# A change to a kernel

A Trainium2 kernel in Tile. Each change is traced through the code before it is run; then its result is given, and at the end why.

## The inputs

From the reference program:

~~~python
D_MODEL = 1024
BATCH = 1
SEQ = 256
DEPTH = 1
NSA_HEADS = 8
NSA_KV_GROUPS = 2
NSA_HPG = NSA_HEADS // NSA_KV_GROUPS
NSA_HEAD_DIM = 64
CMP_BLOCK = 32
CMP_STRIDE = 16
CMP_HIDDEN = 256
SLC_BLOCK = 64
SLC_COUNT = 16
WINDOW = 512
Q_BLOCK = 128
ROPE_THETA = 500000.0
ROPE_DIM = NSA_HEAD_DIM // 4
RET_HEADS = 4
RET_HEAD_DIM = 128
RET_CHUNK = 128
RET_ROT_BASE = 10000.0
MLP_HIDDEN = 4 * D_MODEL
NORM_EPS = 1e-6
NEG = -1e30
BIG = 1e30
NSA_Q_W = NSA_HEADS * NSA_HEAD_DIM
NSA_KV_W = NSA_KV_GROUPS * NSA_HEAD_DIM
RET_W = RET_HEADS * RET_HEAD_DIM
IN_SIZES = (NSA_Q_W, NSA_KV_W, NSA_KV_W, NSA_KV_W, NSA_KV_W, NSA_KV_W, NSA_KV_W, 3 * NSA_HEADS,
            RET_W, RET_W, RET_W, RET_W, D_MODEL, D_MODEL)
IN_WIDTH = sum(IN_SIZES)
MEM_LEN = 256
EPS = 1e-6
CHUNK = 64
SSD_D_INNER = D_MODEL
SSD_HEAD_DIM = 64
SSD_HEADS = SSD_D_INNER // SSD_HEAD_DIM
SSD_GROUPS = 2
SSD_STATE = 128
SSD_CONV = 4
SSD_CONV_CH = SSD_D_INNER + 2 * SSD_GROUPS * SSD_STATE
DT_MIN = 1e-3
def setup_inputs(seed=0):
    out = dict(first_inputs(seed))
    for name, value in second_inputs(seed + 1).items():
        if name != "x":
            out[name + "_2"] = value
    return out
def setup_inputs(seed=0):
    import zlib
    import numpy as np
    out = dict(_drawn_inputs(seed))
    spreads = {}
    factors = {'norm_mix': 2.808,
     'cmp_pos_k': 8.0,
     'cmp_pos_v': 2.811,
     'norm_mix_2': 2.838,
     'ssd_conv_b_2': 4.543,
     'ssd_norm_2': 5.445,
     'gla_b_a_2': 8.0,
     'gla_norm_2': 8.0,
     'norm_xattn_2': 8.0,
     'norm_mem_2': 8.0,
     'norm_ffn_2': 12.1,
     'norm_final_2': 8.011,
     'ssd_D_2': 8.0}
    for name, (base, spread) in spreads.items():
        noise = np.random.default_rng([zlib.crc32(name.encode()), seed]).standard_normal(out[name].shape)
        drawn = base * np.exp(spread * noise) if base else spread * noise
        out[name] = __import__('jax').numpy.asarray(drawn.astype(out[name].dtype))
    for name, factor in factors.items():
        out[name] = (out[name] * factor).astype(out[name].dtype)
    return out
~~~

## The kernel

This version passes the check below. Parts that the changes do not touch are left out, as marked.

~~~python
import math
from contextlib import ExitStack
from itertools import chain
import numpy as np
import ml_dtypes
import concourse.bass as bass
import concourse.bacc as bacc
import concourse.tile as tile
from concourse import mybir
from concourse.bass_utils import run_bass_kernel_spmd
F32 = mybir.dt.float32
F32R = mybir.dt.float32r
BF16 = mybir.dt.bfloat16
I32 = mybir.dt.int32
AF = mybir.ActivationFunctionType
OP = mybir.AluOpType
AX = mybir.AxisListType.X
P = 128
EPS = 1e-6
NEG = -1e30
NUNITS = 314
UNIT = 1024
WARM = 14
C_ID, C_TRI, C_RST, C_INV, C_MC, C_AV, C_I94, C_BM, C_SEL, C_N = 0, 128, 256, 512, 584, 614, 616, 646, 654, 670
A_PEK, A_PEV, A_CK2, A_CV2, A_N = 0, 16, 32, 288, 416
B_CONV, B_BA, B_DTB, B_AL, B_D, B_A2, B_N = 0, 60, 64, 80, 96, 112, 624
G_MIX, G_MLP, G_FIN, G_MIX2, G_XATT, G_MEM, G_FFN, G_FIN2, G_SSD, G_GLA, G_NUM = range(11)
BUFS = dict(
    raw=4, wh=8, wl=8, hh=5, hl=5, xr=2, g2=9, k2=14, gd=10, sc=24,
)
class Halves:
    def __init__(self, hi, lo):
        self.hi, self.lo = hi, lo
    def parts(self, k, ts=slice(None)):
        return self.hi[k // 4][:, k % 4, ts], self.lo[k // 4][:, k % 4, ts]
class Builder:
    def __init__(self, ctx, tc, d):
        self.tc, self.nc, self.d = tc, tc.nc, d
        self.pool = ctx.enter_context(tc.tile_pool(name="sb", bufs=1))
        self.psum = ctx.enter_context(tc.tile_pool(name="ps", bufs=1, space=bass.MemoryType.PSUM))
        self.n = 0
        self.keys = []
        self.have = {}
        self.stream = iter(())
    def T(self, tag, shape, dt=F32, bufs=None):
        self.n += 1
        return self.pool.tile(shape, dt, tag=tag, name=f"{tag}_{self.n}", bufs=bufs or BUFS.get(tag, 1))
    def S(self, n, tag="sc"):
        return self.T(tag, [P, n])
    def PS(self, tag="sm"):
        self.n += 1
        return self.psum.tile([P, 512], F32, tag=tag, name=f"{tag}_{self.n}", bufs={"acc": 4, "sm": 3, "po": 1}[tag])
    def pump(self, n=1):
        for _ in range(n):
            next(self.stream, None)
    def need(self, key):
        while key not in self.have:
            next(self.stream)
        return self.have.pop(key)
    def flush(self):
        for _ in self.stream:
            pass
    def load(self, w, c0, ncol, k, nk):
        nc = self.nc
        i = len(self.keys)
        self.keys.append((w, c0, ncol, k, nk))
        raw, wh, wl = self.T("raw", [P, UNIT]), self.T("wh", [P, UNIT], F32R), self.T("wl", [P, UNIT], F32R)
        m = nk * ncol
        nc.sync.dma_start(raw[:, :m], self.d["wbig"][i, :, :m])
        nc.scalar.copy(wh[:, :m], raw[:, :m])
        nc.vector.tensor_sub(wl[:, :m], raw[:, :m], wh[:, :m].bitcast(F32))
        cs = [slice(j * ncol, (j + 1) * ncol) for j in range(nk)]
        return [(wh[:, c], wl[:, c]) for c in cs]
    def units(self, w, c0, ncol, K, k0=0):
        n = UNIT // ncol
        return [x for k in range(k0, k0 + K, n) for x in self.load(w, c0, ncol, k, min(n, k0 + K - k))]
    def mm(self, out, lhsT, rhs, start, stop):
        self.nc.tensor.matmul(out, lhsT, rhs, start=start, stop=stop)
    def tr(self, out, src):
        n = src.shape[0]
        self.nc.tensor.transpose(out, src, self.ident[:n, :n])
    def split(self, hi, lo, src):
        return self.nc.scalar.copy(hi, src), self.nc.vector.tensor_sub(lo, src, hi.bitcast(F32))
    def tok_mm(self, o, src, ws, t):
        K = len(ws)
        for k, (wh, wl) in enumerate(ws):
            hi, lo = src.parts(k, slice(t * P, (t + 1) * P))
            self.mm(o, hi, wh, k == 0, False)
            self.mm(o, hi, wl, False, False)
            self.mm(o, lo, wh, False, k == K - 1)
    def gemm_tok(self, w, c0s, ncol, src, K=8, rest=None, mid=None, ahead=3, others=()):
        us, n = [], UNIT // ncol
        for c0 in c0s:
            us.append([])
            for k in range(0, K, n):
                with ExitStack() as order:
                    if rest and (c0 != c0s[0] or k >= ahead * n):
                        for x in self.first:
                            order.enter_context(self.tc.issue_after(x.ins))
                    us[-1] += self.load(w, c0, ncol, k, min(n, K - k))
                if c0 == c0s[0] and k // n in others:
                    others[k // n]()
        acc = [[self.PS("acc") for _ in range(2)] for _ in c0s]
        for t in range(2):
            if rest and t:
                rest()
            for g in range(len(c0s)):
                if mid and t and g == len(c0s) - 1:
                    mid(acc)
                self.tok_mm(acc[g][t][:, :ncol], src, us[g], t)
        return acc
    def s_tok(self, key, w, c0, ncol, src, done, K=8):
        acc = [self.PS("acc") for _ in range(2)]
        n = UNIT // ncol
        for k0 in range(0, K, n):
            ws = self.load(w, c0, ncol, k0, min(n, K - k0))
            for t in range(2):
                o = acc[t][:, :ncol]
                for j, (wh, wl) in enumerate(ws):
                    k = k0 + j
                    hi, lo = src.parts(k, slice(t * P, (t + 1) * P))
                    self.mm(o, hi, wh, k == 0, False)
                    self.mm(o, hi, wl, False, False)
                    self.mm(o, lo, wh, False, k == K - 1)
            if k0 + n < K:
                yield
        self.have[key] = done(acc)
        yield
    def s_feat(self, key, w, c0, src, done, K=8):
        acc = self.PS("acc")
        ws = self.units(w, c0, 256, K)
        self.feat_mm(acc, ws, src, 0)
        if K > 4:
            yield
        self.feat_mm(acc, ws, src, 1)
        self.have[key] = done(acc)
        yield
    def feat_mm(self, acc, ws, src, f):
        K = len(ws)
        o, fs = acc[:, f * 256:(f + 1) * 256], slice(f * P, (f + 1) * P)
        for k, (wh, wl) in enumerate(ws):
            hi, lo = src.parts(k)
            self.mm(o, wh[:, fs], hi, k == 0, False)
            self.mm(o, wh[:, fs], lo, False, False)
            self.mm(o, wl[:, fs], hi, False, k == K - 1)
    def gemm_feat(self, w, c0, src, K=8, tag="acc"):
        ws = self.units(w, c0, 256, K)
        acc = self.PS(tag)
        for f in range(2):
            self.feat_mm(acc, ws, src, f)
        return acc
    def gain(self, i, eng=None):
        g = [self.T("k2", [P, 512]) for _ in range(2)]
        for q in range(2):
            (eng or self.nc.gpsimd).dma_start(g[q], self.d["gains"][i:i + 1, q * 512:(q + 1) * 512].broadcast_to((P, 512)))
        return g
    def rstd(self, ssq, n, count, scale=1.0, eps=None):
        r = self.S(n)
        self.nc.vector.tensor_scalar(r, ssq, scale / count, scale * EPS if eps is None else eps * EPS, op0=OP.mult, op1=OP.add)
        return self.rsqrt(r, n)
    def rsqrt(self, r, n):
        r2 = self.S(n)
        self.nc.gpsimd.tensor_tensor(r2, r, self.mhalf[:, :n], op=OP.pow)
        return r2
    def norm_scale(self, src, junk):
        ssq = self.S(2)
        for q in range(2):
            self.nc.scalar.activation(junk[q], src[q], AF.Square, scale=1.0 / 32, accum_out=ssq[:, q:q + 1])
        r = self.S(1)
        self.nc.vector.tensor_scalar(r, ssq[:, 0:1], ssq[:, 1:2], EPS, op0=OP.add, op1=OP.add)
        return self.rsqrt(r, 1)
    def norm_rows(self, src, g, out=None):
        two = lambda x: x if isinstance(x, list) else [x[:, 0:512], x[:, 512:1024]]
        src = two(src)
        hn = [self.T("g2", [P, 512]) for _ in range(2)]
        r = self.norm_scale(src, hn)
        for q in range(2):
            self.nc.vector.scalar_tensor_tensor(hn[q] if out is None else two(out)[q], src[q], r, g[q], op0=OP.mult, op1=OP.mult)
        return hn
    def norm_T(self, src, g, t, dst):
        rows = self.norm_rows(src, g)
        def turn():
            for q, x in enumerate(rows):
                self.to_T(x, t, dst, 4, q)
        return turn
    def norm_next(self, i, change):
        g = self.gain(i)
        hT = self.newT()
        turns = []
        def then(t):
            turns.append(self.norm_T(self.xr[t], g, t, hT))
            if t == 0:
                turns[0]()
                self.first = self.mark
        change(then)
        return hT, turns[1]
    def newT(self, n=2):
        return Halves([self.T("hh", [P, 4, 256], F32R) for _ in range(n)], [self.T("hl", [P, 4, 256], F32R) for _ in range(n)])
    def to_T(self, rows, t, dst, n=8, b0=0):
        for k0 in range(0, n, 4):
            ps = self.PS()
            for j in range(4):
                self.tr(ps[:, j * P:(j + 1) * P], rows[:, (k0 + j) * P:(k0 + j + 1) * P])
            v = ps.rearrange("p (a b) -> p a b", a=4)
            ts = slice(t * P, (t + 1) * P)
            self.mark = self.split(dst.hi[b0 + k0 // 4][:, :, ts], dst.lo[b0 + k0 // 4][:, :, ts], v)
    def tanh_half(self, out, src):
        self.nc.scalar.activation(out, src, AF.Tanh, scale=0.5)
    def start(self):
# ... lines 210 to 217 left out
        for _ in range(WARM):
            self.mm(ps, zero[:, :P], zero, True, True)
        self.xr = [self.T("xr", [P, 1024]) for _ in range(2)]
        rows = [self.T("k2", [1, 512]) for _ in range(2)]
        for q, eng in enumerate((nc.sync, nc.scalar)):
            eng.dma_start(self.xr[0][:, q * 512:(q + 1) * 512], d["x"][0:P, q * 512:(q + 1) * 512])
            nc.gpsimd.dma_start(rows[q], d["gains"][G_MIX:G_MIX + 1, q * 512:(q + 1) * 512])
        self.cst = self.T("cst", [P, C_N])
# ... lines 226 to 235 left out
        self.ones = self.T("ones", [P, P], F32R)
        nc.scalar.copy(self.ones, ones)
    def first_norm(self, t, dst):
        nc = self.nc
        src = [self.xr[t][:, q * 512:(q + 1) * 512] for q in range(2)]
        hn = [self.T("g2", [P, 512]) for _ in range(2)]
        ssq = self.S(2)
        nc.scalar.activation(hn[0], src[0], AF.Square, scale=1.0 / 32, accum_out=ssq[:, 0:1])
# ... lines 244 to 250 left out
    def rope_tables(self):
        nc = self.nc
        pf = self.S(2)
        nc.vector.tensor_copy(pf, self.posi)
        inv = self.cst[:, C_INV:C_INV + 72]
        ang, k, r, a = [self.T("k2", [P, 2, 72]) for _ in range(4)]
        for t in range(2):
            nc.vector.tensor_scalar(ang[:, t], inv, pf[:, t:t + 1], None, op0=OP.mult)
        magic = 12582912.0
        nc.vector.tensor_scalar(k, ang, 1.0 / (2 * math.pi), magic, op0=OP.mult, op1=OP.add)
        nc.vector.tensor_scalar(k, k, magic, None, op0=OP.subtract)
        c1 = 6.28125
        c2 = 0.0019350051879882812
        c3 = 2 * math.pi - c1 - c2
        nc.vector.scalar_tensor_tensor(r, k, -c1, ang, op0=OP.mult, op1=OP.add)
        nc.vector.scalar_tensor_tensor(r, k, -c2, r, op0=OP.mult, op1=OP.add)
        nc.vector.scalar_tensor_tensor(r, k, -c3, r, op0=OP.mult, op1=OP.add)
        lim = 3.1415925
        nc.vector.tensor_scalar(r, r, lim, -lim, op0=OP.min, op1=OP.max)
        nc.scalar.activation(a, r, AF.Abs)
        hp = self.S(1)
        nc.vector.memset(hp, math.pi / 2)
        self.C = self.T("ropec", [P, 2, 2, 72])
        self.Sn = self.T("ropes", [P, 2, 2, 72])
        for h in range(2):
            nc.scalar.activation(self.C[:, :, h], a, AF.Sin, bias=hp, scale=-1.0)
            nc.scalar.activation(self.Sn[:, :, h], r, AF.Sin, scale=-1.0 if h == 0 else 1.0)
    def rope(self, out, x, t, nh, f0, nf, tmp):
        nc = self.nc
        shape = (P, nh, 2, nf)
        c = self.C[:, t, None, :, f0:f0 + nf].broadcast_to(shape)
        s = self.Sn[:, t, None, :, f0:f0 + nf].broadcast_to(shape)
        t1, t2 = tmp
        nc.vector.tensor_tensor(t1, x, c, op=OP.mult)
        nc.vector.tensor_tensor(t2[:, :, 0], x[:, :, 1], s[:, :, 0], op=OP.mult)
        nc.vector.tensor_tensor(t2[:, :, 1], x[:, :, 0], s[:, :, 1], op=OP.mult)
        nc.vector.tensor_tensor(out, t1, t2, op=OP.add)
    def rope16(self, rows, t, nh):
        v = rows.rearrange("p (h e) -> p h e", e=64)[:, :, 0:16].rearrange("p h (a b) -> p h a b", a=2)
        tmp = [self.T("rtmp", [P, nh, 2, 8], bufs=2) for _ in range(2)]
        self.rope(v, v, t, nh, 0, 8, tmp)
    def compress(self, src, pe, w1, w2v, is_v):
# ... lines 293 to 309 left out
        for q in range(4):
            for j, (wh, wl) in enumerate(self.load(w1, 0, 256, 4 * q, 4)):
                x = xs[q][:, j]
                self.mm(ph[:, :256], x, wh, q + j == 0, False)
                self.mm(ph[:, :256], x, wl, False, q + j == 6)
            self.pump()
        hs = self.T("k2", [P, 256])
        nc.scalar.copy(hs, ph[:, :256])
        pt = self.PS()
        for m in range(2):
# ... lines 320 to 345 left out
        vs = self.T("rtmp", [P, 2, 64], F32R, bufs=2)
        nc.scalar.copy(vs, v)
        nc.vector.tensor_sub(vs[64:96], v[64:96], vs[64:96].bitcast(F32))
        return vs
    def heads_T(self, kv, n, outs):
        kr = kv.rearrange("p (h e) -> p h e", e=64)
        for i in range(0, n, 4):
            m = min(4, n - i)
            dup = self.T("k2", [P, 4, 2, 64])
            self.nc.vector.tensor_copy(dup[:, :m], kr[:, i:i + m, None, :].broadcast_to((P, m, 2, 64)))
            for j in range(m):
                self.tr(outs[i // 4][:, j * P:(j + 1) * P], dup[:, j].rearrange("p a e -> p (a e)"))
    def rope_T(self, acc):
        xT = [self.T("g2", [P, 2, 256]) for _ in range(2)]
        for t in range(2):
            o = self.T("k2", [P, 4, 2, 64])
# ... lines 362 to 367 left out
            for i in range(2):
                self.nc.scalar.copy(xT[i][:, :, t * P:(t + 1) * P], ps[:, i * 256:(i + 1) * 256].rearrange("p (a b) -> p a b", a=2))
        return xT
    def keep(self, acc):
        out = []
        for t in range(2):
            x = self.T("g2", [P, 512])
            self.nc.scalar.copy(x, acc[t])
            out.append(x)
        return out
    def silu2(self, acc, mul=None):
        out = []
        for t in range(2):
            x = self.T("g2", [P, 512])
            self.tanh_half(x, acc[t])
            self.nc.vector.scalar_tensor_tensor(x, x, 1.0, acc[t], op0=OP.add, op1=OP.mult)
            if mul is not None:
                self.nc.gpsimd.tensor_tensor(x, x, mul, op=OP.mult)
            out.append(x)
        return out
    def gate_done(self, acc):
        x = self.T("g2", [P, 512])
        self.tanh_half(x, acc)
        return x
    def s_prod(self, gate, yT, w, K):
        def done(acc, i):
            m = self.have.pop(f"{gate}{i}")
            self.nc.vector.scalar_tensor_tensor(m, m, 1.0, acc, op0=OP.add, op1=OP.mult)
            return m
        for i in range(4):
            yield from self.s_feat(f"m{i}", w, i * 256, yT, lambda acc, i=i: done(acc, i), K)
    def stream1(self, hT):
        w = "w_in"
        yield from self.s_tok("rq", w, 1304, 512, hT, self.rope_T)
        yield from self.s_tok("rk", w, 1816, 512, hT, self.rope_T)
        yield from self.s_tok("rv", w, 2328, 512, hT, self.keep)
        yield from self.s_tok("rg", w, 2840, 512, hT, self.silu2)
        for i in range(8):
            yield from self.s_feat(f"{'ab'[i // 4]}{i % 4}", w, 3352 + i * 256, hT, self.gate_done)
    def nsa(self, hT, rest):
        nc, d = self.nc, self.d
        pa = self.T("par", [P, B_N])
        def second():
            nc.sync.dma_start(self.xr[1], d["x"][P:2 * P])
        def small():
            for x, y in ((self.cst[:, P:], d["cst"][:, P:]), (self.cb, d["cb"]), (self.cm, d["cm"]), (self.posi, d["pos"]), (pa[:, :A_N], d["para"])):
                nc.sync.dma_start(x, y)
        akv, aq = self.gemm_tok("w_in", (0, 512), 512, hT, rest=rest, ahead=1, others={1: second, 3: small})
        self.rope_tables()
        kcT, vcT = [self.T("gd", [P, 2, 256]) for _ in range(2)]
        V = [[self.T("gd", [P, 2, 3, 64], F32R) for _ in range(2)] for _ in range(2)]
        def keep_v(t, br, src):
            hi, lo = V[t]
            if br == 0:
                for x in V[t]:
                    nc.vector.tensor_scalar(x[:, :, 1], self.ones.bitcast(F32)[:, None, 0:64].broadcast_to((P, 2, 64)), 0.0, None, op0=OP.mult)
            self.split(hi[:, br, 0::2], lo[:, br, 0::2], src.rearrange("p (g e) -> p g e", g=2))
        Q = [self.T("gd", [P, 2, 256], F32R) for _ in range(4)]
        khi, klo = [self.T(tag, [P, 4, 256], F32R) for tag in ("hh", "hl")]
        gt = self.T("gates", [P, 2, 8, 3])
        kvs, qs = [], []
        for t in range(2):
            kvs.append(self.T("k2", [P, 384]))
            nc.scalar.copy(kvs[t], akv[t][:, :384])
            keep_v(t, 0, akv[t][:, 384:])
            qs.append(self.T("k2", [P, 512]))
            nc.scalar.activation(qs[t], aq[t], AF.Copy, scale=0.125)
        acc, = self.gemm_tok("w_in", (1024,), 280, hT)
        self.stream = self.stream1(hT)
        for t in range(2):
            ts = slice(t * P, (t + 1) * P)
            kv, q = kvs[t], qs[t]
            self.rope16(kv[:, 0:256], t, 4)
            ps, ps2 = self.PS(), self.PS()
            self.heads_T(kv, 6, (ps, ps2))
            v = ps.rearrange("p (h b) -> p h b", h=4)
            v2 = ps2.rearrange("p (h b) -> p h b", h=4)
            self.split(khi[:, 0:2, ts], klo[:, 0:2, ts], v[:, 2:4])
            for dst, s in ((kcT, v), (vcT, v2)):
                nc.vector.tensor_copy(dst[0:64, :, ts], s[0:64, 0:2])
                if t == 0:
                    nc.scalar.copy(dst[64:128, :, 0:127], s[64:128, 0:2, 1:128])
                else:
                    nc.scalar.copy(dst[64:128, :, 127:255], s[64:128, 0:2])
            self.rope16(q, t, 8)
            qps = (self.PS(), self.PS())
            self.heads_T(q, 8, qps)
            for i in range(4):
                pv = qps[i // 2][:, (i % 2) * 256:(i % 2 + 1) * 256].rearrange("p (a b) -> p a b", a=2)
                nc.scalar.copy(Q[i][:, :, ts], pv)
                low = Q[i][64:128, :, ts]
                nc.vector.tensor_sub(low, pv[64:128], low.bitcast(F32))
            self.pump()
        for t in range(2):
# ... lines 462 to 464 left out
            kv = self.T("k2", [P, P])
            nc.scalar.copy(kv, acc[t][:, 0:P])
            keep_v(t, 1, acc[t][:, P:256])
            self.rope16(kv, t, 2)
            ps = self.PS()
            self.heads_T(kv, 2, (ps,))
            ts = slice(t * P, (t + 1) * P)
            self.split(khi[:, 2:4, ts], klo[:, 2:4, ts], ps[:, 0:256].rearrange("p (a b) -> p a b", a=2))
        kcm = self.compress(kcT, pa[:, A_PEK:A_PEK + 16], "ck1", pa[:, A_CK2:A_CK2 + 256].rearrange("p (m e) -> p m e", m=2), False)
        vbd = self.compress(vcT, pa[:, A_PEV:A_PEV + 16], "cv1", pa[:, A_CV2:A_CV2 + 128].rearrange("p (m e) -> p m e", m=2), True)
        pcT = []
        for t in range(2):
            ps = self.PS()
            for h in range(8):
                self.mm(ps[:, h * 30:(h + 1) * 30], Q[h // 2][:, h % 2, t * P:(t + 1) * P], kcm[:, h // 4].rearrange("p i c -> p (i c)"), True, True)
            sc = self.T("cbt", [P, 8, 15], bufs=2)
            pv = ps[:, :240].rearrange("p (h i c) -> p h i c", h=8, i=2)
            nc.vector.tensor_tensor(sc, pv[:, :, 0], self.cst[:, None, C_MC + 15 * t:C_MC + 15 * (t + 1)].broadcast_to((P, 8, 15)), op=OP.add)
            nc.vector.tensor_tensor(sc, pv[:, :, 1], sc, op=OP.add)
            m = self.S(8)
            nc.vector.tensor_reduce(m, sc, axis=AX, op=OP.max)
            nc.vector.tensor_tensor(sc, sc, m[:, :, None].broadcast_to((P, 8, 15)), op=OP.subtract)
            nc.scalar.activation(sc, sc, AF.Exp)
            sm = self.S(8)
            nc.vector.tensor_reduce(sm, sc, axis=AX, op=OP.add)
            rc = self.S(8)
            nc.vector.reciprocal(rc, sm)
# ... lines 492 to 495 left out
            for g in range(2):
                hs = slice(4 * g, 4 * g + 4)
                nc.vector.tensor_tensor(s3[:, :, 0:3, 15 * g:15 * g + 15], sc[:, hs, None, :].broadcast_to((P, 4, 3, 15)),
                                        f[:, hs, None, None].broadcast_to((P, 4, 3, 15)), op=OP.mult)
            pt = self.PS()
            for r in range(4):
                self.tr(pt[:, r * P:(r + 1) * P], s3[:, r].rearrange("p a b -> p (a b)"))
            x = self.T("gd", [P, 4, P], F32R)
            pv = pt.rearrange("p (a b) -> p a b", a=4)
            nc.scalar.copy(x, pv)
            nc.vector.tensor_sub(x[32:64], pv[32:64], x[32:64].bitcast(F32))
            pcT.append(x)
            self.pump()
        return (Q, khi, klo, V), gt, pcT, vbd
    def nsa_rest(self, kv_, gt, pcT, vbd):
# ... lines 511 to 549 left out
        def values(m, t, i, parts, po):
            o = po[:, :256]
            for n, ((br, kb), (eh, el)) in enumerate(parts):
                vh, vl = [y[:, br].rearrange("p a e -> p (a e)")[:, 64 * i:64 * i + P] for y in V[kb]]
                self.mm(o, vh, eh, i == 0 and n == 0, False)
                self.mm(o, vh, el, False, False)
                self.mm(o, vl, eh, False, False)
            if i:
                ts = slice(t * P, (t + 1) * P)
                self.mm(o, vbd.rearrange("p a e -> p (a e)"), pcT[t][:, 2 * m:2 * m + 2], False, True)
                b = slice(2 * m, 2 * m + 2)
                self.split(nT.hi[0][:, b, ts], nT.lo[0][:, b, ts], o.rearrange("p (a b) -> p a b", a=2))
        blocks = [(m, t, i) for m in range(2) for t in range(2) for i in range(2)]
        es, parts, po = {}, {}, None
        for n in range(10):
            if n < 8:
                es[n] = []
                for c in range(2):
                    es[n].append(scores(*blocks[n], c))
                    self.pump()
            else:
                self.pump()
            if 0 < n < 9:
# ... lines 573 to 581 left out
    def retention(self):
# ... lines 583 to 598 left out
        for t in range(2):
            po = self.PS()
            for h in range(4):
                hs = slice(h * P, (h + 1) * P)
                if t == 0:
                    self.mm(po[:, hs], sT[h][:, 0:P], v[0][:, hs], True, True)
                else:
                    self.mm(po[:, hs], sT[h][:, P:256], v[0][:, hs], True, False)
                    self.mm(po[:, hs], sT[h][:, 256:384], v[1][:, hs], False, True)
# ... lines 608 to 613 left out
            for h in range(4):
                hs = slice(h * P, (h + 1) * P)
                nc.vector.scalar_tensor_tensor(o[:, hs], po[:, hs], r[:, h:h + 1], rg[t][:, hs], op0=OP.mult, op1=OP.mult)
            self.pump(2)
            self.to_T(o, t, rT, 4)
        return rT
    def block1(self):
        nc = self.nc
        hT = self.newT()
        self.first_norm(0, hT)
        self.first = self.mark
        def rest():
            with ExitStack() as order:
                for x in self.first:
                    order.enter_context(self.tc.issue_after(x.ins))
                self.first_norm(1, hT)
        side = self.nsa(hT, rest)
        rT = self.retention()
        self.stream = chain(self.stream, self.s_prod("b", rT, "pb", 4))
        nT = self.nsa_rest(*side)
        mix = self.gated("ba", hT, rT, None, 4, nT, "pa", 4)
        hT, rest = self.norm_next(G_MLP, lambda f: self.residual("w_out", mix, f))
        down = self.Down(self, "w_down", 16)
        ups = self.gemm_tok("w_up", (0, 512), 512, hT, rest=rest)
        rows = [[], []]
        for t in range(2):
# ... lines 640 to 644 left out
        for i in range(4, 16):
            up = self.gemm_feat("w_up", i * 256, hT, tag="sm")
            if i == 4:
                for k in range(2):
                    down.rows(k, rows[k], 1.0)
            else:
                down.go(2 if i < 8 else 1)
            r = self.T("k2", [P, 512])
            nc.scalar.activation(r, up, AF.Relu)
# ... lines 654 to 656 left out
        def last(f):
            def then(t):
                self.norm_rows(self.xr[t], g, self.xr[t])
                f(t)
            down.finish(then)
        return self.norm_next(G_MIX2, last)
    class Down:
        def __init__(self, b, w, n):
            self.b, self.w, self.n, self.late, self.acc, self.due = b, w, n, [], None, []
        def split(self, r, scale, hi, lo):
            nc = self.b.nc
            if scale == 1.0:
                self.b.split(hi, lo, r)
            else:
                nc.scalar.activation(hi, r, AF.Copy, scale=scale)
                nc.vector.scalar_tensor_tensor(lo, r, scale, hi.bitcast(F32), op0=OP.mult, op1=OP.subtract)
        def new(self):
            return [self.b.T(tag, [P, 2, 256], F32R) for tag in ("gd", "k2")]
        def rows(self, i, rows, scale):
            us = [self.new() for _ in range(2)]
            for t in range(2):
                ps = self.b.PS(("sm", "po")[t])
                for j in range(4):
                    self.b.tr(ps[:, j * P:(j + 1) * P], rows[t][:, j * P:(j + 1) * P])
                for j in range(2):
                    hi, lo = us[j]
                    ts = slice(t * P, (t + 1) * P)
                    self.split(ps[:, j * 256:(j + 1) * 256].rearrange("p (a b) -> p a b", a=2), scale, hi[:, :, ts], lo[:, :, ts])
            self.due += [(2 * i + j, *us[j]) for j in range(2)]
        def feat(self, i, r, scale):
            hi, lo = self.new()
            self.split(r.rearrange("p (a b) -> p a b", a=2), scale, hi, lo)
            self.due.append((i, hi, lo))
        def go(self, n=1):
            for _ in range(min(n, len(self.due))):
                self.mm(*self.due.pop(0))
        def mm(self, i, hi, lo):
            if self.acc is None:
                self.acc = [[self.b.PS("acc") for _ in range(2)] for _ in range(2)]
            ws = self.b.units(self.w, 0, 1024, 2, 2 * i)
            def part(t, f):
                ts, fs, o = slice(t * P, (t + 1) * P), slice(f * 512, (f + 1) * 512), self.acc[t][f]
                for k, (wh, wl) in enumerate(ws):
                    kk = 2 * i + k
                    self.b.mm(o, hi[:, k, ts], wh[:, fs], kk == 0, False)
                    self.b.mm(o, hi[:, k, ts], wl[:, fs], False, False)
                    self.b.mm(o, lo[:, k, ts], wh[:, fs], False, kk == 2 * self.n - 1)
            if i < self.n - 4:
                for t in range(2):
                    for f in range(2):
                        part(t, f)
            else:
                self.late.append(part)
        def finish(self, then):
            b = self.b
            while self.due:
                self.go()
            for t, f in ((0, 0), (0, 1), (1, 0), (1, 1)):
                for part in self.late:
                    part(t, f)
                x = b.xr[t][:, f * 512:(f + 1) * 512]
                b.nc.vector.tensor_tensor(x, self.acc[t][f], x, op=OP.add)
                if f:
                    then(t)
    def gated(self, gates, hT, aT, wa, Ka, bT, wb, Kb):
        nc = self.nc
        self.flush()
        m1, tb = [[self.need(f"{g}{i}") for i in range(4)] for g in ("m" if wa is None else gates[0], gates[1])]
        def prod(yT, w, K):
            for c0 in range(0, 1024, 256):
                yield self.gemm_feat(w, c0, yT, K)
        for i, pp in enumerate(prod(aT, wa, Ka) if wa else ()):
            m = m1[i]
            nc.vector.scalar_tensor_tensor(m, m, 1.0, pp, op0=OP.add, op1=OP.mult)
        mix = self.newT()
        for i, pp in enumerate(prod(bT, wb, Kb)):
            t, m = tb[i], m1[i]
            nc.vector.scalar_tensor_tensor(t, t, 1.0, pp, op0=OP.add, op1=OP.mult)
            nc.vector.tensor_tensor(t, t, m, op=OP.add)
            tv = t.rearrange("p (a b) -> p a b", a=2)
            b = slice(2 * (i % 2), 2 * (i % 2) + 2)
            hi, lo = mix.hi[i // 2][:, b], mix.lo[i // 2][:, b]
            nc.scalar.activation(hi, tv, AF.Copy, scale=0.5)
            nc.vector.scalar_tensor_tensor(lo, tv, 0.5, hi.bitcast(F32), op0=OP.mult, op1=OP.subtract)
        return mix
    def residual(self, w, src, then):
        def add(acc, t=0):
            for f in range(2):
                x = self.xr[t][:, f * 512:(f + 1) * 512]
                self.nc.vector.tensor_tensor(x, acc[f][t], x, op=OP.add)
            then(t)
        add(self.gemm_tok(w, (0, 512), 512, src, mid=add), 1)
    def dt_gate(self, hT, pb):
        nc = self.nc
        ps = self.PS()
        ws = self.load("w_dta", 0, P, 0, 8)
        for k, (wh, wl) in enumerate(ws):
            hi, lo = hT.parts(k)
            self.mm(ps[:, :256], wh, hi, k == 0, False)
            self.mm(ps[:, :256], wh, lo, False, False)
            self.mm(ps[:, :256], wl, hi, False, k == 7)
        xT = self.T("k2", [P, 256])
        nc.scalar.copy(xT, ps[:, :256])
        a1T = self.T("ropes", [P, 256], F32R)
        nc.scalar.copy(a1T, ps[:, :256])
        nc.vector.tensor_sub(a1T[32:64], ps[32:64, :256], a1T[32:64].bitcast(F32))
        x = self.PS()
# ... lines 764 to 781 left out
        A = self.T("dtA", [P, 16])
# ... lines 783 to 792 left out
        for t in range(2):
# ... lines 794 to 796 left out
            if t == 1:
                nc.scalar.activation(ecs, ps[:, 0:16], AF.Exp)
            else:
                self.mm(ps[:, 16:32], self.ones.bitcast(F32), a[:, 0], True, True)
                nc.vector.tensor_tensor(eds, ps[:, 16:32], ncs[:, 0], op=OP.add)
# ... lines 802 to 806 left out
        pv = ps[:, :256].rearrange("p (t n) -> p t n", t=2)
        nc.scalar.copy(csT, pv)
        nc.vector.tensor_sub(csT[32:48], pv[32:48], csT[32:48].bitcast(F32))
        dh = self.T("dth", [P, 16])
# ... lines 811 to 813 left out
        return dt, dh, csT, ncs, ecs, eds, a1T
    def z_gate(self, hT, rest):
        nc = self.nc
        acc = self.gemm_tok("w_in2", (1536, 2048), 512, hT, rest=rest)
        z = [[self.T("g2", [P, 512]) for _ in range(2)] for _ in range(2)]
        for t in range(2):
            for g in range(2):
                self.tanh_half(z[t][g], acc[g][t])
                nc.vector.scalar_tensor_tensor(z[t][g], z[t][g], 1.0, acc[g][t], op0=OP.add, op1=OP.mult)
        return z
# ... lines 824 to 838 left out
        def q_done(i, acc):
            q = dec[i][0]
            self.nc.vector.scalar_tensor_tensor(q, acc.rearrange("p (f n) -> p f n", f=2), 128.0 ** -0.5, q, op0=OP.mult, op1=OP.mult)
            return True
        def k_done(i, acc):
            for x in dec[i][1:3]:
                self.nc.vector.tensor_tensor(x, acc.rearrange("p (f n) -> p f n", f=2), x, op=OP.mult)
            return True
# ... lines 847 to 862 left out
    def ssd(self, hT, pb, dts, z, dec):
        nc = self.nc
        dt, dh, csT, ncs, ecs, eds, a1T = dts
        BT, CT = [self.conv(pb, i, self.gemm_feat("w_in2", i * 256, hT)) for i in (4, 5)]
# ... lines 867 to 875 left out
        X, Y, st, cbts, Ls, py = {}, {}, {}, {}, {}, {}
        def prepare(g):
            hs = slice(8 * g, 8 * g + 8)
            xc = [self.need(f"c{2 * g + i}") for i in range(2)]
            for t in range(2):
# ... lines 881 to 892 left out
            st[g] = self.T("k2", [P, 512])
            nc.scalar.copy(st[g], ps)
        def decays(g, t, q):
            ts = slice(t * P, (t + 1) * P)
            if q == 0:
                pc = self.PS()
# ... lines 899 to 903 left out
            L = self.T("k2", [P, 4, P])
# ... lines 905 to 913 left out
        def products(g, t, q):
            ts = slice(t * P, (t + 1) * P)
            hs = slice(8 * g, 8 * g + 8)
            if q == 0:
                py[g, t] = self.PS("po")
            L = Ls.pop((g, t, q))
# ... lines 920 to 955 left out
    def gla_decays(self, pb, a1T):
        nc = self.nc
        ch = lambda x: x.rearrange("p h (c n) -> p (h c) n", n=64)
        us, es, ks = [[self.T("gd", [P, 2, 256]) for _ in range(2)] for _ in range(3)]
        w2 = pb[:, B_A2:B_A2 + 512]
        a2 = self.T("gd", [P, 512], F32R)
        nc.scalar.copy(a2, w2)
        nc.vector.tensor_sub(a2[64:96], w2[64:96], a2[64:96].bitcast(F32))
        for i, (u, e) in enumerate(zip(us, es)):
            ps = self.PS("acc")
            for f in range(2):
# ... lines 967 to 971 left out
        with self.tc.issue_after(last.ins):
            for e in es:
                nc.scalar.activation(e, e, AF.Ln, bias=1.0)
        for u, e in zip(us, es):
            nc.vector.scalar_tensor_tensor(u, u, 0.0, e, op0=OP.min, op1=OP.subtract)
            for f in range(2):
                nc.vector.tensor_tensor_scan(e[:, f], self.rst, u[:, f], 0.0, op0=OP.mult, op1=OP.add)
        res = []
        for i, (u, e, k) in enumerate(zip(us, es, ks)):
            nc.vector.tensor_tensor(ch(k), ch(e)[:, :, 63:64].broadcast_to((P, 8, 64)), ch(e), op=OP.subtract)
            nc.scalar.activation(k, k, AF.Exp, scale=1.0 / 16)
# ... lines 983 to 988 left out
    def gla(self, dec_):
        nc = self.nc
        yT = self.newT()
        late = []
        c0, c1 = slice(0, 64), slice(64, 128)
        half = lambda ps: ps[:, :256].rearrange("p (a b) -> p a b", a=2)
        for i in range(2):
# ... lines 996 to 998 left out
            for t in range(2):
                A = self.T("k2", [P, 2, P])
# ... lines 1001 to 1003 left out
                for f in range(2):
                    for key, kc, qc in ((kt, c0, c0), (kh, c0, c1), (kt, c1, c1)):
                        self.mm(pv[kc, f, qc], key[:, f, t * P:(t + 1) * P][:, kc], qt[:, f, t * P:(t + 1) * P][:, qc], True, True)
                nc.scalar.copy(A[c0, :, c1], pv[c0, :, c1])
                for c in (c0, c1):
                    nc.vector.copy_predicated(A[c, :, c], self.cm[c, None, :].broadcast_to((64, 2, 64)), pv[c, :, c])
                att.append(A)
            self.pump()
            ks, qs = [self.T("k2", [P, 2, P]) for _ in range(2)]
            for f in range(2):
                nc.vector.tensor_scalar(ks[:, f, c0], kh[:, f, c0], dec[:, 4 * f + 1:4 * f + 2], None, op0=OP.mult)
                nc.vector.tensor_scalar(qs[:, f, c1], qt[:, f, 192:256], dec[:, 4 * f + 2:4 * f + 3], None, op0=OP.mult)
            nc.gpsimd.tensor_copy(ks[:, :, c1], kh[:, :, c1])
            nc.gpsimd.tensor_copy(qs[:, :, c0], qt[:, :, 128:192])
            ps = self.PS()
            for f in range(2):
                self.tr(ps[:, f * P:(f + 1) * P], ks[:, f])
            khr = self.T("k2", [P, 2, P])
            nc.scalar.copy(khr, half(ps))
            self.pump()
            ps = self.PS()
            for f in range(2):
                self.mm(ps[:, f * 256:(f + 1) * 256], khr[:, f], v[0][:, f * 256:(f + 1) * 256], True, True)
            st = self.T("k2", [P, 2, 256])
            nc.scalar.copy(st, ps.rearrange("p (a b) -> p a b", a=2))
            self.pump()
            for t in range(2):
                po = self.PS()
                for f in range(2):
                    fs = slice(f * 256, (f + 1) * 256)
                    self.mm(po[:, fs], att[t][:, f], v[t][:, fs], True, t == 0)
                    if t:
# ... lines 1036 to 1042 left out
                for f in range(2):
                    fs = slice(f * 256, (f + 1) * 256)
                    nc.vector.scalar_tensor_tensor(o[:, fs], po[:, fs], r[:, f:f + 1], r_[t][:, fs], op0=OP.mult, op1=OP.mult)
                self.pump()
# ... lines 1047 to 1052 left out
    def memory(self):
        g = self.gain(G_MEM)
        mT = self.newT()
        for t in range(2):
            m = [self.T("k2", [P, 512]) for _ in range(2)]
            for q in range(2):
                self.nc.gpsimd.dma_start(m[q], self.d["mem"][t * P:(t + 1) * P, q * 512:(q + 1) * 512])
            self.norm_T(m, g, t, mT)()
        return mT
    def stream3(self, mT):
        for f in range(2):
            yield from self.s_tok(f"xv{f}", "w_xkv", 1024 + f * 512, 512, mT, lambda acc: [self.parts_of(a) for a in acc])
    def parts_of(self, src, scale=1.0, tags=("g2", "gd")):
        hi, lo = [self.T(tag, [P, 512], F32R) for tag in tags]
        if scale == 1.0:
            self.split(hi, lo, src)
        else:
            self.nc.scalar.activation(hi, src, AF.Copy, scale=scale)
            self.nc.vector.scalar_tensor_tensor(lo, src, scale, hi.bitcast(F32), op0=OP.mult, op1=OP.subtract)
        return hi, lo
    def mm3(self, out, a, b, ca, cb, start, stop):
        self.mm(out, a[0][:, ca], b[0][:, cb], start, False)
        self.mm(out, a[0][:, ca], b[1][:, cb], False, False)
        self.mm(out, a[1][:, ca], b[0][:, cb], False, stop)
    def xattn(self, hT, rest, mT):
        nc = self.nc
        kT = []
        for i in range(4):
            kT.append(self.parts_of(self.gemm_feat("w_xkv", i * 256, mT)))
            if i == 1:
                rest()
        qT = [self.parts_of(self.gemm_feat("w_xq", i * 256, hT), 1.0 / 16, ("k2", "k2")) for i in range(4)]
        self.stream = self.stream3(mT)
        es, pT = [], []
        def scores(h):
            ps = self.PS()
            for t in range(2):
                for k in range(2):
                    q0 = k * 256 + t * P
                    self.mm3(ps[:, t * 256:(t + 1) * 256], qT[h], kT[h], slice(q0, q0 + P), slice(k * 256, (k + 1) * 256), k == 0, k == 1)
            m = self.S(2)
            nc.vector.tensor_reduce(m, ps.rearrange("p (a b) -> p a b", a=2), axis=AX, op=OP.max, negate=True)
# ... lines 1095 to 1103 left out
        def turn(h):
            pt = self.PS()
            for kb in range(2):
                for t in range(2):
                    self.tr(pt[:, (2 * kb + t) * P:(2 * kb + t + 1) * P], es[h][:, t, kb * P:(kb + 1) * P])
            pT.append(self.parts_of(pt, 1.0, ("k2", "k2")))
# ... lines 1110 to 1117 left out
        for h in range(4):
            po = self.PS()
            for f in range(2):
                for kb in range(2):
                    c = h * 256 + f * P
                    self.mm3(po[:, f * 256:(f + 1) * 256], v[c // 512][kb], pT[h], slice(c % 512, c % 512 + P), slice(kb * 256, (kb + 1) * 256), kb == 0, kb == 1)
            b = slice(2 * (h % 2), 2 * (h % 2) + 2)
            self.split(oT.hi[h // 2][:, b], oT.lo[h // 2][:, b], po.rearrange("p (a b) -> p a b", a=2))
        return self.norm_next(G_FFN, lambda f: self.residual("w_xo", oT, f))
    def ffn(self, hT, rest, then):
        nc = self.nc
        down = self.Down(self, "w_ffo", 11)
# ... lines 1130 to 1149 left out
        down.finish(then)
    def block2(self, hT, rest):
        nc, d = self.nc, self.d
        pb = self.T("par", [P, B_N])
# ... lines 1154 to 1161 left out
        hT, rest = self.norm_next(G_XATT, lambda f: self.residual("w_o", mix, f))
        hT, rest = self.xattn(hT, rest, mT)
        g = self.gain(G_FIN2)
        def last(t):
            x = [self.xr[t][:, q * 512:(q + 1) * 512] for q in range(2)]
            y = [self.T("k2", [P, 512]) for _ in range(4)]
            nc.vector.tensor_tensor(y[0], x[0], g[0], op=OP.mult)
            r = self.norm_scale(x, y[2:])
            nc.scalar.activation(y[0], y[0], AF.Copy, scale=r)
            nc.vector.scalar_tensor_tensor(y[1], x[1], r, g[1], op0=OP.mult, op1=OP.mult)
            for q, eng in enumerate((nc.sync, nc.scalar)):
                eng.dma_start(d["out"][t * P:(t + 1) * P, q * 512:(q + 1) * 512], y[q])
        self.ffn(hT, rest, last)
def layout(inp):
    A = {k: np.asarray(v) for k, v in inp.items()}
# ... lines 1177 to 1179 left out
    W = {"w_in": np.concatenate([w[:, slice(*o[k])] for k in ("kc", "ks", "vc", "vs", "q", "kw", "vw", "g", "rq", "rk", "rv", "rg", "ga", "gb")], 1)}
# ... lines 1181 to 1192 left out
    D = {"x": A["x"][0], "mem": A["mem_2"][0], "pos": np.ascontiguousarray(A["positions"].reshape(2, P).T)}
# ... lines 1194 to 1203 left out
    D["gains"] = np.stack([A["norm_mix"][0], A["norm_mlp"][0], A["norm_final"], A["norm_mix_2"][0], A["norm_xattn_2"][0], A["norm_mem_2"][0],
                           A["norm_ffn_2"][0], A["norm_final_2"], A["ssd_norm_2"][0], np.tile(A["gla_norm_2"][0], 4)])
    D.update(constants())
    return W, {k: np.ascontiguousarray(v) for k, v in D.items()}
def constants():
# ... lines 1209 to 1236 left out
    return {"cst": c, "cb": cb, "cm": cm, "decay": dec.astype(f)}
def wbig(W, keys):
    out = np.zeros((NUNITS, P, UNIT), np.float32)
    for i, (w, c0, nc_, k0, nk) in enumerate(keys):
        out[i, :, :nk * nc_] = W[w][k0 * P:(k0 + nk) * P, c0:c0 + nc_].reshape(nk, P, nc_).transpose(1, 0, 2).reshape(P, nk * nc_)
    return out
def program(tc, d):
    with ExitStack() as ctx:
        b = Builder(ctx, tc, d)
        b.start()
        b.block2(*b.block1())
    assert len(b.keys) == NUNITS, len(b.keys)
    return b.keys
def kernel(**inputs):
    W, D = layout(inputs)
    nc = bacc.Bacc("TRN2", target_bir_lowering=False, num_devices=1)
    d = {k: nc.dram_tensor(f"in_{k}_dram", v.shape, mybir.dt.from_np(v.dtype), kind="ExternalInput").ap() for k, v in D.items()}
    d["wbig"] = nc.dram_tensor("in_wbig_dram", (NUNITS, P, UNIT), F32, kind="ExternalInput").ap()
    d["out"] = nc.dram_tensor("out_0_dram", (256, 1024), F32, kind="ExternalOutput").ap()
    with tile.TileContext(nc, schedule_with_timeline_sim=True) as tc:
        keys = program(tc, d)
    arrays = {f"in_{k}_dram": v for k, v in D.items()}
    arrays["in_wbig_dram"] = wbig(W, keys)
    r = run_bass_kernel_spmd(nc, [arrays], core_ids=[0])
    return r.results[0]["out_0_dram"].reshape(1, 256, 1024)
~~~

## The check

Each version is built for the chip and then run in the instruction-level simulator with its race detector on. The run must end, and the outputs must be finite and agree with the reference within bounds. A version can fail by a data race, a semaphore race, a deadlock, NaN or inf, wrong values, a read of memory that it has not written, or a refusal by the build. The simulator fills memory that was never written with NaN and refuses most reads of bytes that still belong to an earlier tile. Tile gives a tile its slot at its first write; tiles of one tag take their slots in the order in which the code first writes them, while other ready work may be reordered; a deadlock over slots is found when the kernel is built. The race detector takes semaphore waits and drains, with what follows from them, as order. Queue order serves between TensorE's matmuls and transposes, except in the row-tile case below; on another engine it does not order a compute instruction's write after an earlier compute instruction's read, whatever the distance. It also counts as data races, when nothing orders them, two engines on one PSUM bank and 32-partition quadrant, reads included; two matmuls from different row tiles of one tiling mode into one bank and quadrant; and two Pool instructions in which different Q7 cores both read or both write the same 16 partitions, the cores being counted from each operand's start partition. A wait on an engine's compute instruction covers its earlier compute instructions. Most reads of SBUF or PSUM bytes last written under another tensor's name are refused, padding included.

## Change 1, to the kernel above

~~~diff
--- before.py
+++ after.py
@@ -18,15 +18,15 @@
 P = 128
 EPS = 1e-6
 NEG = -1e30
-NUNITS = 314
-UNIT = 1024
+NUNITS = 170
+UNIT = 2048
 WARM = 14
 C_ID, C_TRI, C_RST, C_INV, C_MC, C_AV, C_I94, C_BM, C_SEL, C_N = 0, 128, 256, 512, 584, 614, 616, 646, 654, 670
 A_PEK, A_PEV, A_CK2, A_CV2, A_N = 0, 16, 32, 288, 416
 B_CONV, B_BA, B_DTB, B_AL, B_D, B_A2, B_N = 0, 60, 64, 80, 96, 112, 624
 G_MIX, G_MLP, G_FIN, G_MIX2, G_XATT, G_MEM, G_FFN, G_FIN2, G_SSD, G_GLA, G_NUM = range(11)
 BUFS = dict(
-    raw=4, wh=8, wl=8, hh=5, hl=5, xr=2, g2=9, k2=14, gd=10, sc=24,
+    raw=2, wh=4, wl=4, hh=5, hl=5, xr=2, g2=9, k2=14, gd=10, sc=24,
 )
 class Halves:
     def __init__(self, hi, lo):
@@ -88,8 +88,8 @@
             self.mm(o, hi, wh, k == 0, False)
             self.mm(o, hi, wl, False, False)
             self.mm(o, lo, wh, False, k == K - 1)
-    def gemm_tok(self, w, c0s, ncol, src, K=8, rest=None, mid=None, ahead=3, others=()):
-        us, n = [], UNIT // ncol
+    def gemm_tok(self, w, c0s, ncol, src, K=8, rest=None, mid=None, ahead=2, others=(), unit=UNIT):
+        us, n = [], unit // ncol
         for c0 in c0s:
             us.append([])
             for k in range(0, K, n):
@@ -112,17 +112,18 @@
     def s_tok(self, key, w, c0, ncol, src, done, K=8):
         acc = [self.PS("acc") for _ in range(2)]
         n = UNIT // ncol
-        for k0 in range(0, K, n):
-            ws = self.load(w, c0, ncol, k0, min(n, K - k0))
+        for k0 in range(0, K, 2):
+            if k0 % n == 0:
+                ws = self.load(w, c0, ncol, k0, min(n, K - k0))
             for t in range(2):
                 o = acc[t][:, :ncol]
-                for j, (wh, wl) in enumerate(ws):
-                    k = k0 + j
+                for k in (k0, k0 + 1):
+                    wh, wl = ws[k % n]
                     hi, lo = src.parts(k, slice(t * P, (t + 1) * P))
                     self.mm(o, hi, wh, k == 0, False)
                     self.mm(o, hi, wl, False, False)
                     self.mm(o, lo, wh, False, k == K - 1)
-            if k0 + n < K:
+            if k0 + 2 < K:
                 yield
         self.have[key] = done(acc)
         yield
@@ -412,7 +413,7 @@
         def small():
             for x, y in ((self.cst[:, P:], d["cst"][:, P:]), (self.cb, d["cb"]), (self.cm, d["cm"]), (self.posi, d["pos"]), (pa[:, :A_N], d["para"])):
                 nc.sync.dma_start(x, y)
-        akv, aq = self.gemm_tok("w_in", (0, 512), 512, hT, rest=rest, ahead=1, others={1: second, 3: small})
+        akv, aq = self.gemm_tok("w_in", (0, 512), 512, hT, rest=rest, ahead=1, others={1: second, 3: small}, unit=1024)
         self.rope_tables()
         kcT, vcT = [self.T("gd", [P, 2, 256]) for _ in range(2)]
         V = [[self.T("gd", [P, 2, 3, 64], F32R) for _ in range(2)] for _ in range(2)]
~~~

### Trace

1. The diff, hunk by hunk.
 - `NUNITS` goes 314 to 170 and `UNIT` 1024 to 2048. This touches the width of `raw`, `wh` and `wl`, the `wbig` shape and the final assert.
 - `BUFS` goes to `raw=2, wh=4, wl=4`, which changes slot counts.
 - `gemm_tok` gets `ahead=2` and a parameter `unit=UNIT`, with `n = unit // ncol`. This touches the number of loads per call.
 - `s_tok` steps k by 2, loads only when `k0 % n == 0`, and indexes `ws[k % n]`.
 - The first `gemm_tok` of `nsa` passes `unit=1024`.

2. Space. `raw` was 4 x 4096 = 16384 bytes and is now 2 x 8192 = 16384. `wh` and `wl` were 8 x 4096 = 32768 each and are now 4 x 8192 = 32768 each. The growth is zero, so the SBUF total does not move.

3. Does the assert `len(b.keys) == NUNITS` hold? It runs while the program is traced, before scheduling, so it would fail first. Old to new loads in block 1:
 - first `gemm_tok`, 8 to 8 (`unit=1024`);
 - the 280-wide call, n = 3 gives 3 loads, n = 7 gives 2;
 - four `s_tok` calls, 16 to 8;
 - eight `s_feat` calls, 16 to 8;
 - `compress`, 2 x 4 = 8 to 8;
 - `pb`, 4 to 4, and `pa`, 4 to 4;
 - `w_out`, 8 to 4, and `w_up` through `gemm_tok`, 8 to 4;
 - twelve `gemm_feat` calls, 24 to 12;
 - `w_down`, 16 x 2 = 32 to 16.
 The sums are 131 and 78. That leaves 183 and 92 for block 2. The visible or implied part there is `w_dta` 1 to 1, `z_gate` 8 to 4, conv B and C 4 to 2, `w_o` 8 to 4, `w_xkv` keys 8 to 4, `w_xq` 8 to 4, `xv` 8 to 4, `w_xo` 8 to 4, `w_ffo` 22 to 11, and the ffn gate and up products 44 to 22. These are 119 and 60. The remainder is 64 against 32, exactly halved, which fits streams of K=8 loads. Parts of `stream2` and `ffn` are left out, but the counts are consistent with 170.

4. `load` with partial units. For `unit=1024`, `m = 2 * 512 = 1024`. The DMA, the copy and the subtraction all use `[:, :m]`, and the slices handed out end at 1024. The upper half of the 2048-wide tile is never read. `wbig` packs from the same key `(w, c0, ncol, k, nk)`. This closes.

5. `s_tok` with ncol=512: n = 4. At k0=0 it loads k 0 to 3 and multiplies k 0 and 1. At k0=2 there is no load, and it uses `ws[2]` and `ws[3]`. At k0=4 it loads k 4 to 7 and uses `ws[0]` and `ws[1]`. At k0=6 it uses `ws[2]` and `ws[3]`, with stop at k=7. The yields come after k0 = 0, 2, 4 and the last one follows `done`, as many as before. The values are right.

6. How many `wh` tiles must live at once in an ordinary two-column `gemm_tok`? With n = 4 and K = 8 there are 2 loads per column and 4 in all, against 4 slots. All four first writes find slots once earlier users finish. This closes. In `Down`, the four late blocks keep 1 unit each, 4 of 4, where before they kept 8 of 8.

7. The first `gemm_tok` of `nsa`: `akv, aq = self.gemm_tok("w_in", (0, 512), 512, ..., unit=1024)`. Here n = 1024 // 512 = 2, so k takes 0, 2, 4, 6 for each of two columns. That is 8 calls of `load`, all written before any matmul of this call. Each makes its own `wh` and `wl` tile, and the tags now have 4 slots. Name the units U0 to U3 (c0=0) and U4 to U7 (c0=512). U0 to U3 fill the four slots. The first write of U4, `nc.scalar.copy(wh[:, :m], raw[:, :m])`, needs U0 released. Can U0 be released without U4?

8. A tile is released after all its accessors. U0 is read by `tok_mm(acc[0][0], ..., us[0], 0)` and again by `tok_mm(acc[0][1], ..., us[0], 1)`, because the loop is `for t in range(2)` outside `for g in range(len(c0s))`. So U0 is freed only after the matmuls of t=1, g=0.

9. Could the scheduler move the t=1, g=0 matmuls ahead of t=0, g=1? Their data inputs, `hT` for t=1 and U0, do not depend on U4. `second` has loaded `xr[1]`, and `rest()` needs no late weight. The PSUM tag has to be considered: `acc` tiles take their slots at first write, in the order in which the code writes them. That order is acc[0][0] (t=0, g=0), acc[1][0] (t=0, g=1), acc[0][1] (t=1, g=0), acc[1][1]. The first write of acc[1][0] is `self.mm(o, hi, wh, k == 0, False)` with `wh` of U4.

10. The cycle therefore reads as follows. The U4 `wh` write waits for the release of U0. The release of U0 waits for the matmuls into acc[0][1]. The first write of acc[0][1] comes after the first write of acc[1][0] in tag order. The first write of acc[1][0] reads U4. Four free `acc` slots do not help, since the order of first writes is what binds. The `wl` write of U4 waits as well, since its subtraction reads U4's `wh`. Before the change the 8 slots held exactly U0 to U7, so no unit waited on another unit of the call for a `wh` or `wl` slot.

11. Does `raw=2` ease or worsen it? A `raw` tile is freed after its copy and its subtraction. U4 and U5 can be fetched into `raw`, but their copies have no `wh` slot. It adds no way out.

12. Remaining places. The 280-wide call gives slices of 7 and 1 chunks, 1960 and 280 columns of 2048, in bounds. `compress` loads stay at 4 x 256 = 1024. `ahead=2` changes only which loads carry `issue_after` edges: k >= 8 is never met for the first column, so only the second column's loads are ordered behind the first half's split, which does not depend on them.

13. Weighing. The assert count works out, space is unchanged and the indices are right, so tracing should finish. The slot cycle of steps 7 to 10 sits in the first product of the kernel and holds on every schedule that keeps tag order. The forecast is a deadlock over `wh`/`wl` slots, found when the kernel is built.

Verdict before the run: it deadlocks (chance of passing: 4 in 100).

### Result

The version deadlocked.

~~~text
DeadlockException: Deadlock detected!
Tile par_730_4086 (needed by I-4087, InstDMACopy from kernel.py::1155) is waiting for a slot of tag 'par' of pool 'sb' (bufs=1); all of that tag's slots are held by par_27_130.
Tile wh_41_162 (needed by I-165, InstTensorCopy from kernel.py::70) is waiting for a slot of tag 'wh' of pool 'sb' (bufs=4); all of that tag's slots are held by wh_29_132, wh_32_138, wh_35_145, wh_38_151.
Tile raw_46_173 (needed by I-176, InstDMACopy from kernel.py::69) is waiting for a slot of tag 'raw' of pool 'sb' (bufs=2); all of that tag's slots are held by raw_40_161, raw_43_167.
If the tiles on a line above must be live at the same time, raise bufs= for their tag or give some of them another tag.
  line 1257, in kernel: with tile.TileContext(nc, schedule_with_timeline_sim=True) as tc:
~~~

## Trying a fix

Steps 7 to 10 found it. `wh_29`, `wh_32`, `wh_35` and `wh_38` are U0 to U3, and `wh_41` is U4; `raw_40` and `raw_43` hold U4 and U5, so `raw_46` is U6. Removing `unit=1024` leaves four units, but needs `NUNITS` 166 and renumbered `others`.

~~~diff
--- before.py
+++ after.py
@@ -19,5 +19,5 @@
 EPS = 1e-6
 NEG = -1e30
-NUNITS = 170
+NUNITS = 166
 UNIT = 2048
 WARM = 14
@@ -414,5 +414,5 @@
             for x, y in ((self.cst[:, P:], d["cst"][:, P:]), (self.cb, d["cb"]), (self.cm, d["cm"]), (self.posi, d["pos"]), (pa[:, :A_N], d["para"])):
                 nc.sync.dma_start(x, y)
-        akv, aq = self.gemm_tok("w_in", (0, 512), 512, hT, rest=rest, ahead=1, others={1: second, 3: small}, unit=1024)
+        akv, aq = self.gemm_tok("w_in", (0, 512), 512, hT, rest=rest, ahead=1, others={0: second, 1: small})
         self.rope_tables()
         kcT, vcT = [self.T("gd", [P, 2, 256]) for _ in range(2)]
~~~

Eight loads become four, matching four `wh` and four `wl` slots, so no weight waits on a later product. The build reached scheduling, so 170 was exact and 166 follows. Only indices 0 and 1 remain per column; both callbacks still run. SBUF totals stay equal. The remaining risk is a later slot cycle in left-out streams, since an `s_tok` unit now lives across yields; the printed calls show none. Chance of passing: 85 in 100.

The patched version passed the check.

The run confirms that four loads fit the four slots and that `NUNITS` 166 is exact; the patched version was not run on a chip. The patch cures the fault and takes back one argument of the change: the half-width units of the first product. `second` now follows a four-chunk load instead of two two-chunk ones. The parameter `unit` stays, but no printed call passes it now, so `n = unit // ncol` takes its default there. The build of the patched version met no slot cycle in the left-out streams either.

## Why change 1 failed

The deciding rule is in the check's text: tiles of one tag are first written in the order in which the code writes them. Applied to `for t in range(2)` outside `for g in range(len(c0s))`, it puts the second column's first product before the first column's reuse at t=1. Before the change `wh=8` and `wl=8` gave each of the eight units its own slot.

On a chip. The build stops while the instructions are being ordered, so no program exists and nothing reaches a chip.

The trace in hindsight. The forecast was right, by the real cause; steps 7 to 10 decided it. The patched version keeps the four late blocks of `Down` in four slots, and it passed.

Step 3 leaned on the left-out `stream2` and parts of `ffn` for the total. The result settles that doubt: the assert runs inside `program`, and the error comes while leaving `TileContext`, so 170 was met. It settles the total only, not how the loads of block 2 divide among the left-out lines. Step 11 said that U4 and U5 could still be fetched into `raw`; the message shows their tiles holding both slots. The wait of `wl`, in step 10, is not named by the message and was not run alone.

To carry over. When a change lowers the slot count of a tag, look for each call that still makes as many tiles as before, and count the tiles that it writes before the last read of its first one against the new slot count. If they do not fit, check whether the order of first writes, in that tag and in the tags that the readers write, lets an early tile be released.
